# A change to a kernel

A Trainium2 kernel in Tile for eight cores. Each change is traced through the code before it is run; then its result is given, and at the end why.

## The inputs

From the reference program:

~~~python
D_MODEL = 1024
BATCH = 1
SEQ = 256
DEPTH = 2
FOX_HEADS = 8
FOX_DIM = 64
DSA_HEADS = 8
DSA_DIM = 64
IDX_HEADS = 8
IDX_DIM = 32
DSA_MAX_TOPK = 256
RET_HEADS = 4
RET_QK_DIM = 64
RET_V_DIM = 128
RET_CHUNK = 128
Q_BLOCK = 128
FFN_HIDDEN = ((8 * D_MODEL + 3 * 256 - 1) // (3 * 256)) * 256
ROPE_THETA = 10000.0
NORM_EPS = 1e-6
FOX_W = FOX_HEADS * FOX_DIM
DSA_W = DSA_HEADS * DSA_DIM
RET_QK_W = RET_HEADS * RET_QK_DIM
RET_V_W = RET_HEADS * RET_V_DIM
N_BRANCH = 3
IN_SIZES = (FOX_W, FOX_W, FOX_W, FOX_HEADS,
            DSA_W, DSA_DIM, DSA_DIM, IDX_HEADS * IDX_DIM, IDX_DIM, IDX_HEADS,
            RET_QK_W, RET_QK_W, RET_V_W, RET_V_W,
            N_BRANCH * D_MODEL)
IN_COLS = sum(IN_SIZES)
kernel_name = 'hybrid_fox_dsa_retention_block'
_drawn_inputs = setup_float32
def setup_float32(seed: int = 0) -> dict:
    key = jax.random.key(0)
    ks = jax.random.split(key, 17)
    def nrm(k, shape, scale):
        return jax.random.normal(k, shape, jnp.float32) * scale
    res_scale = (2.0 * DEPTH) ** -0.5
    return {
        'x': nrm(ks[0], (BATCH, SEQ, D_MODEL), 1.0),
        'ln1_g': 1.0 + nrm(ks[1], (DEPTH, D_MODEL), 0.05),
        'w_in': nrm(ks[2], (DEPTH, D_MODEL, IN_COLS), D_MODEL ** -0.5),
        'fox_b_f': 3.0 + nrm(ks[3], (DEPTH, FOX_HEADS), 0.5),
        'fox_q_norm': 1.0 + nrm(ks[4], (DEPTH, FOX_DIM), 0.05),
        'fox_k_norm': 1.0 + nrm(ks[5], (DEPTH, FOX_DIM), 0.05),
        'dsa_q_norm': 1.0 + nrm(ks[6], (DEPTH, DSA_DIM), 0.05),
        'dsa_k_norm': 1.0 + nrm(ks[7], (DEPTH, DSA_DIM), 0.05),
        'ret_out_norm': 1.0 + nrm(ks[8], (DEPTH, RET_HEADS, RET_V_DIM), 0.05),
        'w_fox_out': nrm(ks[9], (DEPTH, FOX_W, D_MODEL), FOX_W ** -0.5),
        'w_dsa_out': nrm(ks[10], (DEPTH, DSA_W, D_MODEL), DSA_W ** -0.5),
        'w_ret_out': nrm(ks[11], (DEPTH, RET_V_W, D_MODEL), RET_V_W ** -0.5),
        'w_o': nrm(ks[12], (DEPTH, D_MODEL, D_MODEL), D_MODEL ** -0.5 * res_scale),
        'ln2_g': 1.0 + nrm(ks[13], (DEPTH, D_MODEL), 0.05),
        'w_ffn_in': nrm(ks[14], (DEPTH, D_MODEL, 2 * FFN_HIDDEN), D_MODEL ** -0.5),
        'w_ffn_out': nrm(ks[15], (DEPTH, FFN_HIDDEN, D_MODEL), FFN_HIDDEN ** -0.5 * res_scale),
    }
def setup_float32(seed=0):
    import zlib
    import numpy as np
    out = dict(_drawn_inputs(seed))
    spreads = {}
    factors = {'fox_q_norm': 8.0,
     'fox_k_norm': 8.0,
     'dsa_q_norm': 8.0,
     'dsa_k_norm': 8.0,
     'ret_out_norm': 4.727}
    for name, (base, spread) in spreads.items():
        noise = np.random.default_rng([zlib.crc32(name.encode()), seed]).standard_normal(out[name].shape)
        drawn = base * np.exp(spread * noise) if base else spread * noise
        out[name] = jnp.asarray(drawn.astype(out[name].dtype))
    for name, factor in factors.items():
        out[name] = (out[name] * factor).astype(out[name].dtype)
    return out
def setup_inputs():
    return {k: jnp.asarray(v).astype(jnp.bfloat16) for k, v in setup_float32(0).items()}
~~~

## The kernel

This version passes the check below. Parts that the changes do not touch are left out, as marked.

~~~python
import numpy as np
import concourse.bass as bass
from concourse import mybir
from contextlib import ExitStack
BF, F16, F32 = mybir.dt.bfloat16, mybir.dt.float16, mybir.dt.float32
AL = mybir.AluOpType
AF = mybir.ActivationFunctionType
AX = mybir.AxisListType
ET = mybir.EngineType
CORES = ("core_a", "core_b", "hbm")
NEG = -1.0e30
MARK = -3.0e38
EPS = 1e-6
def input_shard_spec():
    return {
        "x": (None, None, CORES),
        "ln1_g": (None, CORES),
        "ln2_g": (None, CORES),
        "w_fox_out": (None, None, CORES),
        "w_dsa_out": (None, None, CORES),
        "w_ret_out": (None, None, CORES),
        "w_o": (None, None, CORES),
        "w_ffn_out": (None, CORES, None),
    }
def _pack(t):
    off, cols, n = {}, [], 0
    for k, v in t.items():
        off[k] = (n, v.shape[1])
        n += v.shape[1]
        cols.append(v)
    return np.ascontiguousarray(np.concatenate(cols, 1)), off
def _tables():
    import ml_dtypes
    f = np.float32
    def rope(half):
        inv = (f(10000.0) ** (-np.arange(half, dtype=f) / f(half))).astype(f)
        ang = np.arange(256, dtype=f)[:, None] * inv[None, :]
        c, s = np.cos(ang).astype(f), np.sin(ang).astype(f)
        return np.concatenate([c, c], 1), np.concatenate([-s, s], 1)
    c64, s64 = rope(32)
    c32, s32 = rope(16)
    def tok(a):
        return a.reshape(2, 128, -1).transpose(1, 0, 2).reshape(128, -1)
# ... lines 44 to 61 left out
    pc2 = np.zeros((8, 128, 256), f)
    pcb = np.zeros((8, 32, 256), f)
    logg = np.log1p(-(2.0 ** (-5.0 - np.arange(4))))
    for r in range(8):
        h, par = r // 2, r % 2
# ... lines 67 to 70 left out
        pc2[r] = dt_.reshape(2, 128, 128).transpose(1, 0, 2).reshape(128, 256)
        rows = r * 32 + np.arange(32)
        pc1[r, :, 0:32] = np.tile(c32[rows].T, (4, 1))
        pc1[r, :, 32:64] = np.tile(s32[rows].T, (4, 1))
        pcb[r] = np.where(k[None, :] <= rows[:, None], 0.0, NEG)
    return tab1, off1, tab2, off2, idb, tabb, pc1, pc2, pcb.astype(ml_dtypes.bfloat16)
def kernel(tc, ins, outs):
    nc = tc.nc
    out = outs[0]
    G = [list(range(8))]
    V, A, P, T, S = nc.vector, nc.scalar, nc.gpsimd, nc.tensor, nc.sync
# ... lines 82 to 89 left out
    pid = nc.partition_id()
    with ExitStack() as es:
# ... lines 92 to 94 left out
        def ps(name, bank, dt=F32):
            return pp.tile([128, 512 if dt == F32 else 1024], dt, name=name, tag=f"bank{bank}")
        def sb(shape, dt, name):
            return pool.tile(shape, dt, name=name)
        def w_(shape, dt, name):
            two = name in ("gs", "m8")
            return wk.tile(shape, dt, name=name, tag=name, bufs=2 if two else 1)
# ... lines 102 to 104 left out
        glf = sb([128, 2, 2], F32, "glf")
# ... lines 106 to 110 left out
        pc2 = sb([128, 256], F32, "pc2")
# ... lines 112 to 116 left out
        def C(k):
            if k in off1:
                o, n = off1[k]
                return ct1[:, o:o + n]
            o, n = off2[k]
            return ct2[:, o:o + n]
# ... lines 123 to 126 left out
        par = pid % 2
        W = []
        for l in range(2):
            W.append(dict(
                wr=ins["w_in"][l].rearrange("(k p) c -> p k c", p=128), fr=ins["w_ffn_in"][l].rearrange("(k p) c -> p k c", p=128),
                WI=sb([128, 8, 297], BF, f"WI{l}"), WA=sb([128, 8, 512], BF, f"WA{l}"), WB=sb([128, 8, 256], BF, f"WB{l}"),
                WG=sb([128, 8, 384], BF, f"WG{l}"), WF=sb([128, 8, 704], BF, "WF"), WO2=sb([128, 3, 1024], BF, "WO2"),
                WFo=sb([64, 8, 128], BF, f"WFo{l}"), WDo=sb([64, 8, 128], BF, f"WDo{l}"), WRo=sb([128, 4, 128], BF, f"WRo{l}"),
                WO=sb([128, 8, 128], BF, f"WO{l}")))
        WS = [sb([128, 8, 256], BF, f"WS{l}") for l in range(2)]
        def swap_wi(E, l):
            dst = WS[l][:].rearrange("p k (a h d) -> p k a h d", a=8, h=2)
            src = W[l]["WI"][:, :, 0:256].rearrange("p k (a h d) -> p k a h d", a=8, h=2)
            for k in range(8):
                E.tensor_copy(dst[:, k], src[:, k, :, ::-1, :])
        def load_wi(l):
            d = W[l]
            for h in range(2):
                S.dma_start(out=d["WI"][:, h * 4:h * 4 + 4, 0:296], in_=d["wr"][:, h * 4:h * 4 + 4, 2184:2480])
            S.dma_start(out=d["WI"][:, :, 296:297], in_=d["wr"][:, :, bass.ds(pid + 1536, 1)])
        def load_a(l, js):
            d, wr = W[l], W[l]["wr"]
            tab = [(1544, pid), (2056, None), (0, pid), (512, pid), (2480, hp), (2736, hp), (1024, pid), (2120, None)]
            for j in js:
                base, idx = tab[j]
                src = wr[:, :, base:base + 64] if idx is None else wr[:, :, bass.ds(idx * 64 + base, 64)]
                S.dma_start(out=d["WA"][:, :, j * 64:(j + 1) * 64], in_=src)
        def load_g(l):
            d, wr = W[l], W[l]["wr"]
            for b in range(3):
                S.dma_start(out=d["WG"][:, :, b * 128:(b + 1) * 128], in_=wr[:, :, bass.ds(pid * 128 + (4016 + b * 1024), 128)])
        def load_b(l):
            d, wr = W[l], W[l]["wr"]
            S.dma_start(out=d["WB"][:, :, 0:128], in_=wr[:, :, bass.ds(hp * 128 + 2992, 128)])
            S.dma_start(out=d["WB"][:, :, 128:256], in_=wr[:, :, bass.ds(hp * 128 + 3504, 128)])
        def load_o(l, part):
            d = W[l]
            if part == 0:
                S.dma_start(out=d["WFo"][:], in_=ins["w_fox_out"][l].rearrange("(r p) c -> p r c", p=64))
                S.dma_start(out=d["WRo"][:], in_=ins["w_ret_out"][l].rearrange("(r p) c -> p r c", p=128))
            else:
                S.dma_start(out=d["WDo"][:], in_=ins["w_dsa_out"][l].rearrange("(r p) c -> p r c", p=64))
                for h in range(2):
                    S.dma_start(out=d["WO"][:, 4 * h:4 * h + 4], in_=ins["w_o"][l, 512 * h:512 * h + 512].rearrange("(r p) c -> p r c", p=128))
        def load_f(l, h):
            d, fr = W[l], W[l]["fr"]
            for u in range(2):
                S.dma_start(out=d["WF"][:, h * 4:h * 4 + 4, u * 352:u * 352 + 352], in_=fr[:, h * 4:h * 4 + 4, bass.ds(pid * 352 + u * 2816, 352)])
        def load_f2(l):
            d = W[l]
            S.dma_start(out=d["WO2"][:, 0:1, :], in_=ins["w_ffn_out"][l, 0:128].rearrange("(r p) c -> p r c", p=128))
            S.dma_start(out=d["WO2"][:, 1:2, :], in_=ins["w_ffn_out"][l, 128:256].rearrange("(r p) c -> p r c", p=128))
            S.dma_start(out=d["WO2"][0:96, 2, :], in_=ins["w_ffn_out"][l, 256:352, :])
        def gate_load(tile_ap):
            P.memset(tile_ap, 0.0)
        R = dict(
# ... lines 183 to 187 left out
            a20=sb([128, 8, 128], F16, "r_a20"), a21=sb([128, 8, 128], F16, "r_a21"))
        r_out = sb([128, 2, 8, 128], BF, "r_out")
        allbufs = [t[:] for t in R.values()] + [r_out[:]]
        cc = es.enter_context(tc.collective(replica_groups=G, shared_outs=allbufs, sems=26))
        sems = list(cc.sems)
        def xchg(dst, src, pat=None, rearr=None):
            sem = sems.pop(0)
            kw = dict(repeat=pat) if rearr is None else dict(rearrange=rearr)
            inc = cc.remote_dma_broadcast_einops(dst, src, remote_sem=sem, **kw)
            cc.wait_inc(sem, inc, acquire=[dst])
        AGP = "R p f -> S p R f"
        es.enter_context(tc.manual_schedule(engines={ET.PE, ET.Activation, ET.DVE, ET.Pool, ET.SP}))
        S.dma_start(out=xin[:], in_=ins["x"][0].rearrange("(i p) f -> p i f", p=128))
        A.dma_start(out=idb[:], in_=idb_d[:, :])
        A.dma_start(out=gl[:, 0, :], in_=ins["ln1_g"].rearrange("l p -> p l"))
# ... lines 203 to 206 left out
        A.dma_start(out=qk2[:, :, 0, :], in_=ins["dsa_q_norm"][:, :].partition_broadcast(128))
        A.dma_start(out=qk2[:, :, 1, :], in_=ins["dsa_k_norm"][:, :].partition_broadcast(128))
        A.dma_start(out=gl[:, 1, :], in_=ins["ln2_g"].rearrange("l p -> p l"))
        A.dma_start(out=gc2[:, :, 0], in_=ins["fox_q_norm"][:, :].rearrange("l p -> p l"))
        A.dma_start(out=gc2[:, :, 1], in_=ins["fox_k_norm"][:, :].rearrange("l p -> p l"))
# ... lines 212 to 218 left out
        P.memset(nhalf[:], -0.5)
        def warm(n, cols=512):
            dum = ps("dum", 7)
            for _ in range(n):
                T.matmul(dum[:, 0:cols], lhsT=zb[:, 0:128], rhs=zb[:, 0:cols], start=True, stop=True)
# ... lines 224 to 226 left out
        xT = sb([128, 256], F32, "xT0")
        qcol = sb([128, 2, 2], F32, "qcol")
        ronh = sb([128, 2, 128], F32, "ronh")
# ... lines 230 to 240 left out
        def derive_rope(l):
            gsw = qk2[:, l].rearrange("p g (h d) -> p g h d", h=2)[:, :, ::-1, :]
            for i in range(2):
                cv = C("c64")[:, i * 64:(i + 1) * 64].unsqueeze(1).to_broadcast([128, 2, 64])
                P.tensor_tensor(ctr[l][:, i], cv, qk2[:, l], op=AL.mult)
                sv = C("s64")[:, i * 64:(i + 1) * 64].rearrange("p (h d) -> p h d", h=2)
                for g in range(2):
                    P.tensor_tensor(str_[l][:, i, g].rearrange("p (h d) -> p h d", h=2), sv, gsw[:, g], op=AL.mult)
        def derive_misc():
            V.tensor_scalar(qk2[:, :, 0, :], qk2[:, :, 0, :], 0.125, None, op0=AL.mult)
            V.tensor_copy(glf[:, 1, :], gl[:, 1, :])
            V.tensor_scalar(glh[:], glf[:], 0.5, None, op0=AL.mult)
            V.tensor_scalar(qcol[0:64, :, 0], gc2[:, :, 0], 0.125, None, op0=AL.mult)
            V.tensor_copy(qcol[0:64, :, 1], gc2[:, :, 1])
            V.tensor_copy(bff[:], bf2[:, :, 0])
            V.tensor_scalar(ident2[:], idb[:], 2.0, None, op0=AL.mult)
            V.tensor_scalar(ronh[:], ron2[:], 0.5, None, op0=AL.mult)
        def sums(x, s_dst):
            sq = w_([128, 256], F32, "ns_sq")
            for j in range(2):
                A.activation(sq[:, j * 128:(j + 1) * 128], x[:, j * 128:(j + 1) * 128], AF.Square)
            warm(1)
            pt_ = ps("ps_sum", 2)
            for j in range(2):
                T.matmul(pt_[:, j:j + 1], lhsT=sq[:, j * 128:(j + 1) * 128], rhs=onesc[:], start=True, stop=True)
            sm = w_([128, 2], F32, "ns_sm")
            A.activation(sm[:], pt_[:, 0:2], AF.Copy)
            xchg(s_dst[:], sm[:], AGP)
        def rstd_of(s_recv, nm):
            ms = w_([128, 2], F32, "rs_ms")
            V.tensor_reduce(ms[:], s_recv[:].rearrange("p r j -> p j r"), axis=AX.X, op=AL.add)
            var = w_([128, 2], F32, "rs_var")
            V.tensor_scalar(var[:], ms[:], 1.0 / 1024, EPS, op0=AL.mult, op1=AL.add)
            rstd = w_([128, 2], F32, "rstd" + nm)
            P.tensor_tensor(rstd[:], var[:], nhalf[:, 0:2], op=AL.pow)
            return rstd
        def bcast_of(rstd, nm, bank):
            pb = ps("ps_bc", bank)
            for j in range(2):
                T.matmul(pb[:, j * 128:(j + 1) * 128], lhsT=rstd[:, j:j + 1].to_broadcast([128, 128]), rhs=ident, start=True, stop=True)
            rbc = w_([128, 256], F32, "rbc")
            A.activation(rbc[:], pb[:, 0:256], AF.Copy)
            return rbc
        class Soft:
            def __init__(self, nm, st, bk_pt, bk_y, vo, v16):
                self.nm, self.st, self.vo, self.v16 = nm, st, vo, v16
                self.bk_pt, self.bk_y = bk_pt, bk_y
                self.nmx, self.pe, self.rs, self.pn = {}, {}, {}, {}
                self.ptp = self.yps = None
                self.pt = w_([128, 3, 128], F16, "pt" + nm)
                self.y = w_([64, 256], F16, "y" + nm)
            def vmax(self, i):
                n = 128 * (i + 1)
                self.nmx[i] = w_([128, 1], F32, f"nm{self.nm}{i}")
                V.tensor_reduce(self.nmx[i][:], self.st[i][:, 0:n], axis=AX.X, op=AL.max, negate=True)
            def exp(self, i):
                n = 128 * (i + 1)
                self.pe[i] = w_([128, 256], F16, f"pe{self.nm}{i}")
                self.rs[i] = w_([128, 1], F32, f"rs{self.nm}{i}")
                A.activation(self.pe[i][:, 0:n], self.st[i][:, 0:n], AF.Exp, bias=self.nmx[i][:], accum_out=self.rs[i][:])
            def norm(self, i):
                n = 128 * (i + 1)
                ri = w_([128, 1], F32, f"ri{self.nm}{i}")
                V.reciprocal(ri[:], self.rs[i][:])
                self.pn[i] = w_([128, 256], F16, f"pn{self.nm}{i}")
                V.tensor_scalar(self.pn[i][:, 0:n], self.pe[i][:, 0:n], ri[:], None, op0=AL.mult)
            def trans(self, i):
                if self.ptp is None:
                    self.ptp = ps("ptp" + self.nm, self.bk_pt, F16)
                for kt in range(i + 1):
                    b = i + kt
                    T.transpose(self.ptp[:, b * 128:(b + 1) * 128], self.pn[i][:, kt * 128:(kt + 1) * 128], id16[:])
            def cpt(self, i):
                A.activation(self.pt[:, i:2 * i + 1, :], self.ptp[:, i * 128:(2 * i + 1) * 128].rearrange("p (b q) -> p b q", q=128), AF.Copy)
            def pv(self, i):
                if self.yps is None:
                    self.yps = ps("yps" + self.nm, self.bk_y)
                for kt in range(i + 1):
                    T.matmul(self.yps[0:64, i * 128:(i + 1) * 128], lhsT=self.v16[:, kt, self.vo:self.vo + 64], rhs=self.pt[:, i + kt, :],
                             start=(kt == 0), stop=(kt == i))
            def cy(self):
                A.activation(self.y[:], self.yps[0:64, 0:256], AF.Copy)
        hi_t = w_([128, 256], F16, "ns_hi")
        V.tensor_scalar(hi_t[:], xT[:], glf[:, 0, 0:1], None, op0=AL.mult)
        for l in range(2):
            w, r = W[l], R
            hi, lo = r["hi"], r["lo"]
            WI = w["WI"]
            xchg(hi[:], hi_t[:], AGP)
            lo_t = w_([128, 256], F16, "ns_lo")
            V.scalar_tensor_tensor(lo_t[:], xT[:], glf[:, 0, l:l + 1], hi_t[:], op0=AL.mult, op1=AL.subtract)
            sums(xT, r["s1"])
            xchg(lo[:], lo_t[:], AGP)
            gate_load(w["WA"][0:1, 0, 256 * l:256 * l + 1])
            if l == 0:
                load_a(0, (0, 1, 2, 3))
# ... lines 337 to 342 left out
            load_b(l)
            load_g(l)
            load_o(l, 0)
            load_f(l, 0)
            warm(2)
            own = w_([128, 2, 8, 32], F16, "own")
            pK, pQ, pW = ps("pK", 0), ps("pQ", 1), ps("pW", 3)
            if l == 0:
                swap_wi(V, 0)
            V.tensor_copy(own[:, 0], hi[:, :, bass.ds(pid * 32, 32)])
            def idx_pass(q):
                h = (hi, lo)[q]
                st0, sp0 = q == 0, q == 1
                for i in range(2):
                    for k in range(8):
                        T.matmul(pK[:, i * 41:(i + 1) * 41], lhsT=h[:, k, i * 128:(i + 1) * 128], rhs=WI[:, k, 256:297],
                                 start=(st0 and i == 0 and k == 0), stop=(sp0 and i == 1 and k == 7))
                for g in range(2):
                    for k in range(8):
                        T.matmul(pQ[:, g * 32:(g + 1) * 32], lhsT=WI[:, k, g * 128:(g + 1) * 128], rhs=own[:, q, k, :],
                                 start=(st0 and g == 0 and k == 0), stop=False)
                    for k in range(8):
                        T.matmul(pQ[:, 64 + g * 32:64 + (g + 1) * 32], lhsT=WS[l][:, k, g * 128:(g + 1) * 128], rhs=own[:, q, k, :],
                                 start=False, stop=(sp0 and g == 1 and k == 7))
                for k in range(8):
                    T.matmul(pW[0:32, 0:8], lhsT=own[:, q, k, :], rhs=WI[:, k, 288:296], start=(st0 and k == 0), stop=(sp0 and k == 7))
            idx_pass(0)
            rstd = rstd_of(r["s1"], "a")
            if l == 0:
                derive_misc()
# ... lines 373 to 375 left out
            V.tensor_tensor(ckr[:], C("c32").rearrange("p (i d) -> p i d", i=2), rb32, op=AL.mult)
            V.tensor_tensor(skr[:], C("s32").rearrange("p (i d) -> p i d", i=2), rb32, op=AL.mult)
            V.tensor_copy(own[:, 1], lo[:, :, bass.ds(pid * 32, 32)])
            idx_pass(1)
            pKv = pK[:, 0:82].rearrange("p (i c) -> p i c", i=2)
            ka, kb = w_([128, 2, 32], F32, "ka"), w_([128, 2, 32], F32, "kb")
            qa, qb = w_([128, 2, 32], F32, "qa"), w_([128, 2, 32], F32, "qb")
# ... lines 383 to 395 left out
            def proj(bank, c0):
                for i in range(2):
                    for k in range(8):
                        T.matmul(bank[:, i * 128:(i + 1) * 128], lhsT=hi[:, k, i * 128:(i + 1) * 128], rhs=w["WA"][:, k, c0:c0 + 128],
                                 start=(i == 0 and k == 0), stop=(i == 1 and k == 7))
                        yield
            def proj_r():
                for k in range(8):
                    T.matmul(pAr[:, 0:64], lhsT=hi[:, k, bass.ds(par * 128, 128)], rhs=w["WA"][:, k, 256:320], start=(k == 0), stop=False)
                    yield
                for i in range(2):
                    for k in range(8):
                        T.matmul(pAr[:, 64 + i * 64:128 + i * 64], lhsT=hi[:, k, i * 128:(i + 1) * 128], rhs=w["WA"][:, k, 320:384],
                                 start=False, stop=(i == 1 and k == 7))
                        yield
            DT = F32 if l == 0 else F16
            idt = ident if l == 0 else id16[:]
            pAd = ps("pAd", 7)
            dsteps = proj(pAd, 0)
            def fill(st, n):
                for _ in range(n):
                    if next(st, 1) == 1:
                        return
            pkt = ps("pkt", 2)
            for i in range(2):
                T.transpose(pkt[:, i * 128:(i + 1) * 128], ik4[:, i].rearrange("p a d -> p (a d)"), ident)
            ikT = w_([128, 256], F32, "ikT")
            A.activation(ikT[:], pkt[:, 0:256], AF.Copy)
            rj = [rstd[:, i:i + 1] for i in range(2)]
            z = w_([128, 2], F32, "z")
# ... lines 426 to 429 left out
            A.activation(ez[:], az[:], AF.Exp, scale=-1.0)
            if l == 0:
                derive_rope(0)
            if l == 1:
                fill(dsteps, 4)
            piw = ps("piw", 4)
            T.matmul(piw[:, 0:8], lhsT=C("e")[0:32, :], rhs=iw[:], start=True, stop=True)
            iwt = w_([128, 2, 4], F32, "iwt")
            V.tensor_tensor(iwt[:], piw[:, 0:8].rearrange("p (g a) -> p g a", g=2), C("hsel").rearrange("p (g a) -> p g a", g=2), op=AL.mult)
            iws = w_([128, 2], F32, "iws")
# ... lines 440 to 442 left out
                V.tensor_scalar(epw[:, g], C("ep"), iws[:, g:g + 1], None, op0=AL.mult)
            V.tensor_scalar(lq[:], ez[:], -0.257, 0.95, op0=AL.mult, op1=AL.add)
            V.tensor_tensor(lz[:], lq[:], ez[:], op=AL.mult)
            if l == 0:
                warm(1)
            pS = [ps("pS0", 3), ps("pS1", 6)]
            rel = [w_([128, 256], F32, f"rel{g}") for g in range(2)]
            for g in range(2):
                T.matmul(pS[g][:, 0:256], lhsT=bd[:, g].rearrange("p a q -> p (a q)"), rhs=ikT[:], start=True, stop=True)
            A.activation(rel[0][:], pS[0][:, 0:256], AF.Relu)
            A.activation(ey[:], lz[:], AF.Exp, scale=-1.0)
            V.tensor_scalar(rel[1][:], pS[1][:, 0:256], 0.0, None, op0=AL.max)
            V.scalar_tensor_tensor(ey[:], ez[:], 1.0, ey[:], op0=AL.add, op1=AL.mult)
# ... lines 456 to 469 left out
            def nrm_sq(f, bank):
                for i in range(2):
                    for g in range(2):
                        A.activation(qsq[:], bank[:, i * 128 + g * 64:i * 128 + (g + 1) * 64], AF.Square, scale=rj[i], accum_out=ss[f][:, i, g:g + 1])
            def nrm_pow(f):
                P.tensor_scalar(ss[f][:], ss[f][:], 1.0 / 64, EPS, op0=AL.mult, op1=AL.add)
                P.tensor_tensor(ss[f][:], ss[f][:], nhalf[:, 0:4].rearrange("p (i g) -> p i g", i=2), op=AL.pow)
                P.tensor_tensor(fs[f][:], ss[f][:], rstd[:].unsqueeze(2).to_broadcast([128, 2, 2]), op=AL.mult)
            def halves(ap):
                return ap.rearrange("p a (h d) -> p a h d", h=2)
# ... lines 480 to 493 left out
            pAr = ps("pAr", 5)
            fill(proj_r(), 99)
            ro = w_([128, 1], F32, "ro")
            A.activation(ro[:], rstd[:, bass.ds(par, 1)], AF.Copy)
            Ar = w_([128, 3, 64], F32, "Ar")
            for i in range(3):
                A.activation(Ar[:, i], pAr[:, i * 64:(i + 1) * 64], AF.Copy, scale=ro[:] if i == 0 else rj[i - 1])
            t1r = w_([128, 3, 64], F32, "t1r")
# ... lines 502 to 510 left out
            def d_rope(n, a):
                def go():
                    h = lambda x: x.rearrange("p (h d) -> p h d", h=2)
                    if n == 0:
                        V.tensor_tensor(h(t2[:, 1, a]), h(Ad[:, 1, a])[:, ::-1, :], h(str_[l][:, 1, a]), op=AL.mult)
                    elif n == 1:
                        V.tensor_tensor(t1[:, 1, a], Ad[:, 1, a], ctr[l][:, 1, a], op=AL.mult)
                    else:
                        V.tensor_tensor(t1[:, 1, a], t1[:, 1, a], t2[:, 1, a], op=AL.add)
                return go
# ... lines 521 to 562 left out
            for i in range(2):
                for g in range(2):
                    A.activation(Af[:, i, g * 64:g * 64 + 64], pAf[:, i * 128 + g * 64:i * 128 + (g + 1) * 64], AF.Copy, scale=fs[1][:, i, g:g + 1])
            sF = [None, ps("sF1", 3)]
            def decay(i):
                n = 128 * (i + 1)
                for e in range(2):
                    T.matmul(sF[i][:, 0:n], lhsT=lfh[:, e, 0:1].to_broadcast([128, 128]), rhs=negU16[:, 0:n], start=(e == 0), stop=False)
                    if i == 1:
                        T.matmul(sF[i][:, 128:256], lhsT=lfh[:, e, 1:2].to_broadcast([128, 128]), rhs=negU16[:, 0:128], start=False, stop=False)
                T.matmul(sF[i][:, i * 128:n], lhsT=idb[:], rhs=mskb, start=False, stop=False)
            decay(1)
            pTf = ps("pTf", 4, DT)
            qkf = w_([64, 512], DT, f"qkf{l}")
            for a in range(2):
                for i in range(2):
# ... lines 579 to 585 left out
            for i in range(2):
                for a in range(2):
                    T.transpose(pTd[0:64, a * 256 + i * 128:a * 256 + (i + 1) * 128], Ads[:, i, a], idt)
            for i in (1, 0):
                n = 128 * (i + 1)
                T.matmul(sF[i][:, 0:n], lhsT=qkf[:, i * 128:(i + 1) * 128], rhs=qkf[:, 256:256 + n], start=False, stop=True)
            A.activation(qkd[:], pTd[0:64, 0:512], AF.Copy)
            th = w_([128, 3, 256], F32, "th")
            gbank = [5, 7, 7]
            pG = [None] * 3
            def gate_steps(b):
                pG[b] = ps(f"pG{b}", gbank[b])
                for k in range(8):
                    T.matmul(pG[b][:, 0:256], lhsT=w["WG"][:, k, b * 128:(b + 1) * 128], rhs=hi[:, k, :], start=(k == 0), stop=(k == 7))
                    yield
            def gate_mm(b):
                fill(gate_steps(b), 99)
            def gate(b):
                gs = w_([128, 256], F32, "gs")
                V.tensor_tensor(gs[:], pG[b][:, 0:256], rbc[:], op=AL.mult)
                A.activation(th[:, b, :], gs[:], AF.Tanh, scale=0.5)
            prT = ps("prT", 2, F16)
            for i in range(3):
                T.transpose(prT[0:64, i * 128:(i + 1) * 128], Ar16[:, i], id16[:])
# ... lines 610 to 620 left out
            fx.vmax(1)
            fx.vmax(0)
            rv16 = w_([128, 2, 128], F16, "rv16")
            for i in range(2):
                A.activation(rv16[:, i, :], pBk[:, i * 128:(i + 1) * 128], AF.Copy, scale=rj[i])
            fx.exp(1)
            fx.exp(0)
            zg = w_([128, 128], F32, "zg")
            A.activation(zg[:], pBk[:, 256:384], AF.Copy, scale=ro[:])
            tg = w_([128, 128], F32, "tg")
            A.activation(tg[:], zg[:], AF.Tanh, scale=0.5)
            sg = w_([128, 128], F32, "sg")
            P.tensor_tensor(zg[:], zg[:], ronh[:, l], op=AL.mult)
            P.tensor_tensor(sg[:], tg[:], zg[:], op=AL.mult)
            P.tensor_tensor(sg[:], sg[:], zg[:], op=AL.add)
            pAT = ps("pAT", 5)
            for k in range(2):
                T.matmul(pAT[:, k * 128:(k + 1) * 128], lhsT=rT[:, 128 + k * 128:256 + k * 128], rhs=rT[:, 0:128], start=True, stop=True)
            at = w_([128, 2, 128], F16, "at")
            V.tensor_tensor(at[:], pAT[:, 0:256].rearrange("p (k q) -> p k q", k=2), pc2[:].rearrange("p (k q) -> p k q", k=2), op=AL.mult)
            fx.norm(1)
            fx.norm(0)
            gsteps = gate_steps(1)
            fill(gsteps, 4)
            for i in (1, 0):
                n = 128 * (i + 1)
                for j in range(4):
                    T.matmul(sD[i][:, 0:n], lhsT=selb[:, j, :], rhs=r["mk"][:, i * 4 + j, 0:n], start=False, stop=(j == 3))
            ds_ = Soft("d", sD, 0, 3, 64, v16)
            fx.trans(1)
            fx.trans(0)
            fx.cpt(1)
            fx.cpt(0)
            pO = ps("pO", 2)
            for k in range(2):
                T.matmul(pO[:, 256:384], lhsT=at[:, k, :], rhs=rv16[:, k, :], start=(k == 0), stop=(k == 1))
            osq = w_([128, 128], F32, "osq")
            oss = w_([128, 1], F32, "oss")
            ds_.vmax(1)
            ds_.vmax(0)
            A.activation(osq[:], pO[:, 256:384], AF.Square, accum_out=oss[:])
            V.tensor_scalar(oss[:], oss[:], 1.0 / 128, EPS, op0=AL.mult, op1=AL.add)
            orr = w_([128, 1], F32, "orr")
            P.tensor_tensor(orr[:], oss[:], nhalf[:, 0:1], op=AL.pow)
            fx.pv(1)
            fx.pv(0)
            ds_.exp(1)
            ds_.exp(0)
            fx.cy()
            xchg(r["yf"][:], fx.y[:], AGP)
            fill(gsteps, 99)
            ds_.norm(1)
            ds_.norm(0)
            yr = w_([128, 128], F16, "yr")
            V.scalar_tensor_tensor(yr[:], pO[:, 256:384], orr[:], sg[:], op0=AL.mult, op1=AL.mult)
            ds_.trans(1)
            ds_.trans(0)
            ds_.cpt(1)
            ds_.cpt(0)
            pyr = ps("pyr", 6, F16)
            T.transpose(pyr[:, 0:128], yr[:], id16[:])
            yrT = w_([128, 128], F16, "yrT")
            A.activation(yrT[:], pyr[:, 0:128], AF.Copy)
            xchg(r["yr"][:], yrT[:], AGP)
            ds_.pv(1)
            ds_.pv(0)
            ds_.cy()
            xchg(r["yd"][:], ds_.y[:], AGP)
            gate_load(w["WF"][0:1, 4, 0:1])
            load_f(l, 1)
            gate(1)
            gate_mm(0)
            gate(0)
            gate_mm(2)
            gate(2)
            pf = ps("pf", 6)
            for k in range(8):
                T.matmul(pf[:, 0:256], lhsT=w["WFo"][:, k, :], rhs=r["yf"][:, k, :], start=(k == 0), stop=(k == 7))
            mf = w_([128, 256], F32, "mf")
            V.scalar_tensor_tensor(mf[:], th[:, 0, :], 1.0, pf[:, 0:256], op0=AL.add, op1=AL.mult)
            pr = ps("pr", 2)
            for i in range(2):
                for k in range(4):
                    T.matmul(pr[:, i * 128:(i + 1) * 128], lhsT=w["WRo"][:, k, :], rhs=r["yr"][:, 2 * k + i, :], start=(i == 0 and k == 0), stop=(i == 1 and k == 3))
            mr = w_([128, 256], F32, "mr")
            V.scalar_tensor_tensor(mr[:], th[:, 2, :], 1.0, pr[:, 0:256], op0=AL.add, op1=AL.mult)
            V.tensor_tensor(mf[:], mf[:], mr[:], op=AL.add)
            md = w_([128, 256], F32, "md")
            mg = w_([128, 256], F16, "mg")
            pd = [ps("pd0", 1), ps("pd1", 4)]
            for i in range(2):
                c = slice(i * 128, (i + 1) * 128)
                for k in range(8):
                    T.matmul(pd[i][:, 0:128], lhsT=w["WDo"][:, k, :], rhs=r["yd"][:, k, c], start=(k == 0), stop=(k == 7))
                V.scalar_tensor_tensor(md[:, c], th[:, 1, c], 1.0, pd[i][:, 0:128], op0=AL.add, op1=AL.mult)
                V.tensor_tensor(mg[:, c], md[:, c], mf[:, c], op=AL.add)
            xchg(r["m"][:], mg[:], AGP)
            warm(9)
            h2_t = w_([128, 256], F16, "ns_hi")
            x1 = sb([128, 256], F32, f"x1_{l}")
            po = [ps("po0", 3), ps("po1", 5)]
# ... lines 722 to 724 left out
                    T.matmul(po[i][:, 0:128], lhsT=w["WO"][:, k, :], rhs=r["m"][:, k, c], start=(k == 0), stop=(k == 7))
                V.scalar_tensor_tensor(x1[:, c], po[i][:, 0:128], 0.5, xT[:, c], op0=AL.mult, op1=AL.add)
                V.tensor_scalar(h2_t[:, c], x1[:, c], glf[:, 1, l:l + 1], None, op0=AL.mult)
            xchg(r["h2"][:], h2_t[:], AGP)
            sums(x1, r["s2"])
            gate_load(w["WO2"][0:1, 0, 0:1])
            load_f2(l)
# ... lines 732 to 751 left out
            def up_mm(dst, i, q):
                for k in range(8):
                    T.matmul(dst[:, 0:352], lhsT=r["h2"][:, k, i * 128:(i + 1) * 128], rhs=w["WF"][:, k, q * 352:(q + 1) * 352], start=(k == 0), stop=(k == 7))
            def act_g(i):
                tt = w_([128, 352], F32, f"tt{i}")
                A.activation(tt[:], pg[i][:, 0:352], AF.Tanh, scale=rh[:, i:i + 1])
                w1 = w_([128, 352], F32, f"w1{i}")
                V.scalar_tensor_tensor(w1[:], tt[:], 1.0, pg[i][:, 0:352], op0=AL.add, op1=AL.mult)
                V.scalar_tensor_tensor(hh[i][:], pu[i][:, 0:352], r2[:, i:i + 1], w1[:], op0=AL.mult, op1=AL.mult)
            def trans(i):
                pth = ps(f"pth{i}", 3, F16)
                for c in range(3):
                    n = 128 if c < 2 else 96
                    T.transpose(pth[0:n, c * 128:(c + 1) * 128], hh[i][:, c * 128:c * 128 + n], id16[:])
                A.activation(hT[i][:, 0:2, :], pth[:, 0:256].rearrange("p (c q) -> p c q", c=2), AF.Copy)
                V.tensor_copy(hT[i][0:96, 2, :], pth[0:96, 256:384])
# ... lines 768 to 796 left out
            if l == 0:
                x2 = sb([128, 256], F32, "x2_0")
                hi_t = w_([128, 256], F16, "ns_hi")
                for i in range(2):
                    c = slice(i * 128, (i + 1) * 128)
                    for k in range(8):
                        T.matmul(px[i][:, 0:128], lhsT=id16[:], rhs=r[f"a2{i}"][:, k, :], start=(k == 0), stop=(k == 7))
                    if i == 0:
                        warm(2)
                    V.scalar_tensor_tensor(hi_t[:, c], px[i][:, 0:128], glh[:, 0, 1:2], xg[:, c], op0=AL.mult, op1=AL.add)
                    V.scalar_tensor_tensor(x2[:, c], px[i][:, 0:128], 0.5, x1[:, c], op0=AL.mult, op1=AL.add)
                xT = x2
            else:
                ob = [sb([128, 128], BF, f"ob{i}") for i in range(2)]
                for i in range(2):
                    T.matmul(px[i][:, 0:128], lhsT=x1[:, i * 128:(i + 1) * 128], rhs=ident2[:], start=True, stop=False)
# ... lines 813 to 819 left out
~~~

## The check

Each version is built for the chip and then run in the instruction-level simulator with its race detector on. The run must end, and the outputs must be finite and agree with the reference within bounds. A version can fail by a data race, a semaphore race, a deadlock, NaN or inf, wrong values, a read of memory that it has not written, or a refusal by the build. The simulator fills memory that was never written with NaN and refuses most reads of bytes that still belong to an earlier tile. Tile gives a tile its slot at its first write; tiles of one tag take their slots in the order in which the code first writes them, while other ready work may be reordered; a deadlock over slots is found when the kernel is built. The race detector takes semaphore waits and drains, with what follows from them, as order. Queue order serves between TensorE's matmuls and transposes, except in the row-tile case below; on another engine it does not order a compute instruction's write after an earlier compute instruction's read, whatever the distance. It also counts as data races, when nothing orders them, two engines on one PSUM bank and 32-partition quadrant, reads included; two matmuls from different row tiles of one tiling mode into one bank and quadrant; and two Pool instructions in which different Q7 cores both read or both write the same 16 partitions, the cores being counted from each operand's start partition. A wait on an engine's compute instruction covers its earlier compute instructions. Most reads of SBUF or PSUM bytes last written under another tensor's name are refused, padding included.

## Change 1, to the kernel above

~~~diff
--- before.py
+++ after.py
@@ -188,7 +188,7 @@
             a20=sb([128, 8, 128], F16, "r_a20"), a21=sb([128, 8, 128], F16, "r_a21"))
         r_out = sb([128, 2, 8, 128], BF, "r_out")
         allbufs = [t[:] for t in R.values()] + [r_out[:]]
-        cc = es.enter_context(tc.collective(replica_groups=G, shared_outs=allbufs, sems=26))
+        cc = es.enter_context(tc.collective(replica_groups=G, shared_outs=allbufs, sems=33))
         sems = list(cc.sems)
         def xchg(dst, src, pat=None, rearr=None):
             sem = sems.pop(0)
@@ -326,11 +326,12 @@
             w, r = W[l], R
             hi, lo = r["hi"], r["lo"]
             WI = w["WI"]
-            xchg(hi[:], hi_t[:], AGP)
-            lo_t = w_([128, 256], F16, "ns_lo")
-            V.scalar_tensor_tensor(lo_t[:], xT[:], glf[:, 0, l:l + 1], hi_t[:], op0=AL.mult, op1=AL.subtract)
-            sums(xT, r["s1"])
-            xchg(lo[:], lo_t[:], AGP)
+            if l == 0:
+                xchg(hi[:], hi_t[:], AGP)
+                lo_t = w_([128, 256], F16, "ns_lo")
+                V.scalar_tensor_tensor(lo_t[:], xT[:], glf[:, 0, l:l + 1], hi_t[:], op0=AL.mult, op1=AL.subtract)
+                sums(xT, r["s1"])
+                xchg(lo[:], lo_t[:], AGP)
             gate_load(w["WA"][0:1, 0, 256 * l:256 * l + 1])
             if l == 0:
                 load_a(0, (0, 1, 2, 3))
@@ -343,20 +344,18 @@
             load_b(l)
             load_g(l)
             load_o(l, 0)
-            load_f(l, 0)
             warm(2)
             own = w_([128, 2, 8, 32], F16, "own")
             pK, pQ, pW = ps("pK", 0), ps("pQ", 1), ps("pW", 3)
             if l == 0:
                 swap_wi(V, 0)
-            V.tensor_copy(own[:, 0], hi[:, :, bass.ds(pid * 32, 32)])
-            def idx_pass(q):
+            def idx_k(q, i):
                 h = (hi, lo)[q]
+                for k in range(8):
+                    T.matmul(pK[:, i * 41:(i + 1) * 41], lhsT=h[:, k, i * 128:(i + 1) * 128], rhs=WI[:, k, 256:297],
+                             start=(q == 0 and i == 0 and k == 0), stop=(q == 1 and i == 1 and k == 7))
+            def idx_q(q):
                 st0, sp0 = q == 0, q == 1
-                for i in range(2):
-                    for k in range(8):
-                        T.matmul(pK[:, i * 41:(i + 1) * 41], lhsT=h[:, k, i * 128:(i + 1) * 128], rhs=WI[:, k, 256:297],
-                                 start=(st0 and i == 0 and k == 0), stop=(sp0 and i == 1 and k == 7))
                 for g in range(2):
                     for k in range(8):
                         T.matmul(pQ[:, g * 32:(g + 1) * 32], lhsT=WI[:, k, g * 128:(g + 1) * 128], rhs=own[:, q, k, :],
@@ -366,7 +365,16 @@
                                  start=False, stop=(sp0 and g == 1 and k == 7))
                 for k in range(8):
                     T.matmul(pW[0:32, 0:8], lhsT=own[:, q, k, :], rhs=WI[:, k, 288:296], start=(st0 and k == 0), stop=(sp0 and k == 7))
-            idx_pass(0)
+            V.tensor_copy(own[:, 0], hi[:, :, bass.ds(pid * 32, 32)])
+            if l == 0:
+                idx_k(0, 0)
+            else:
+                idx_k(0, 0)
+                warm(1)
+                idx_k(1, 0)
+                warm(1)
+            idx_k(0, 1)
+            idx_q(0)
             rstd = rstd_of(r["s1"], "a")
             if l == 0:
                 derive_misc()
@@ -376,7 +384,10 @@
             V.tensor_tensor(ckr[:], C("c32").rearrange("p (i d) -> p i d", i=2), rb32, op=AL.mult)
             V.tensor_tensor(skr[:], C("s32").rearrange("p (i d) -> p i d", i=2), rb32, op=AL.mult)
             V.tensor_copy(own[:, 1], lo[:, :, bass.ds(pid * 32, 32)])
-            idx_pass(1)
+            if l == 0:
+                idx_k(1, 0)
+            idx_k(1, 1)
+            idx_q(1)
             pKv = pK[:, 0:82].rearrange("p (i c) -> p i c", i=2)
             ka, kb = w_([128, 2, 32], F32, "ka"), w_([128, 2, 32], F32, "kb")
             qa, qb = w_([128, 2, 32], F32, "qa"), w_([128, 2, 32], F32, "qb")
@@ -419,6 +430,12 @@
             pkt = ps("pkt", 2)
             for i in range(2):
                 T.transpose(pkt[:, i * 128:(i + 1) * 128], ik4[:, i].rearrange("p a d -> p (a d)"), ident)
+            piw = ps("piw", 4)
+            T.matmul(piw[:, 0:8], lhsT=C("e")[0:32, :], rhs=iw[:], start=True, stop=True)
+            if l == 1:
+                fill(dsteps, 6)
+            else:
+                warm(1)
             ikT = w_([128, 256], F32, "ikT")
             A.activation(ikT[:], pkt[:, 0:256], AF.Copy)
             rj = [rstd[:, i:i + 1] for i in range(2)]
@@ -430,10 +447,6 @@
             A.activation(ez[:], az[:], AF.Exp, scale=-1.0)
             if l == 0:
                 derive_rope(0)
-            if l == 1:
-                fill(dsteps, 4)
-            piw = ps("piw", 4)
-            T.matmul(piw[:, 0:8], lhsT=C("e")[0:32, :], rhs=iw[:], start=True, stop=True)
             iwt = w_([128, 2, 4], F32, "iwt")
             V.tensor_tensor(iwt[:], piw[:, 0:8].rearrange("p (g a) -> p g a", g=2), C("hsel").rearrange("p (g a) -> p g a", g=2), op=AL.mult)
             iws = w_([128, 2], F32, "iws")
@@ -443,12 +456,12 @@
                 V.tensor_scalar(epw[:, g], C("ep"), iws[:, g:g + 1], None, op0=AL.mult)
             V.tensor_scalar(lq[:], ez[:], -0.257, 0.95, op0=AL.mult, op1=AL.add)
             V.tensor_tensor(lz[:], lq[:], ez[:], op=AL.mult)
-            if l == 0:
-                warm(1)
             pS = [ps("pS0", 3), ps("pS1", 6)]
             rel = [w_([128, 256], F32, f"rel{g}") for g in range(2)]
             for g in range(2):
                 T.matmul(pS[g][:, 0:256], lhsT=bd[:, g].rearrange("p a q -> p (a q)"), rhs=ikT[:], start=True, stop=True)
+            if l == 1:
+                fill(dsteps, 4)
             A.activation(rel[0][:], pS[0][:, 0:256], AF.Relu)
             A.activation(ey[:], lz[:], AF.Exp, scale=-1.0)
             V.tensor_scalar(rel[1][:], pS[1][:, 0:256], 0.0, None, op0=AL.max)
@@ -494,7 +507,9 @@
             pAr = ps("pAr", 5)
             fill(proj_r(), 99)
             ro = w_([128, 1], F32, "ro")
+            rho = w_([128, 1], F32, "rho")
             A.activation(ro[:], rstd[:, bass.ds(par, 1)], AF.Copy)
+            A.activation(rho[:], rstd[:, bass.ds(par, 1)], AF.Copy, scale=0.5)
             Ar = w_([128, 3, 64], F32, "Ar")
             for i in range(3):
                 A.activation(Ar[:, i], pAr[:, i * 64:(i + 1) * 64], AF.Copy, scale=ro[:] if i == 0 else rj[i - 1])
@@ -563,6 +578,19 @@
             for i in range(2):
                 for g in range(2):
                     A.activation(Af[:, i, g * 64:g * 64 + 64], pAf[:, i * 128 + g * 64:i * 128 + (g + 1) * 64], AF.Copy, scale=fs[1][:, i, g:g + 1])
+            th = w_([128, 3, 256], F32, "th")
+            gbank = [5, 7, 7]
+            pG = [None] * 3
+            def gate_steps(b):
+                pG[b] = ps(f"pG{b}", gbank[b])
+                for k in range(8):
+                    T.matmul(pG[b][:, 0:256], lhsT=w["WG"][:, k, b * 128:(b + 1) * 128], rhs=hi[:, k, :], start=(k == 0), stop=(k == 7))
+                    yield
+            def gate(b):
+                gs = w_([128, 256], F32, "gs")
+                V.tensor_tensor(gs[:], pG[b][:, 0:256], rbc[:], op=AL.mult)
+                A.activation(th[:, b, :], gs[:], AF.Tanh, scale=0.5)
+            g1 = gate_steps(1)
             sF = [None, ps("sF1", 3)]
             def decay(i):
                 n = 128 * (i + 1)
@@ -572,6 +600,7 @@
                         T.matmul(sF[i][:, 128:256], lhsT=lfh[:, e, 1:2].to_broadcast([128, 128]), rhs=negU16[:, 0:128], start=False, stop=False)
                 T.matmul(sF[i][:, i * 128:n], lhsT=idb[:], rhs=mskb, start=False, stop=False)
             decay(1)
+            fill(g1, 4)
             pTf = ps("pTf", 4, DT)
             qkf = w_([64, 512], DT, f"qkf{l}")
             for a in range(2):
@@ -586,24 +615,11 @@
             for i in range(2):
                 for a in range(2):
                     T.transpose(pTd[0:64, a * 256 + i * 128:a * 256 + (i + 1) * 128], Ads[:, i, a], idt)
+            fill(g1, 4)
             for i in (1, 0):
                 n = 128 * (i + 1)
                 T.matmul(sF[i][:, 0:n], lhsT=qkf[:, i * 128:(i + 1) * 128], rhs=qkf[:, 256:256 + n], start=False, stop=True)
             A.activation(qkd[:], pTd[0:64, 0:512], AF.Copy)
-            th = w_([128, 3, 256], F32, "th")
-            gbank = [5, 7, 7]
-            pG = [None] * 3
-            def gate_steps(b):
-                pG[b] = ps(f"pG{b}", gbank[b])
-                for k in range(8):
-                    T.matmul(pG[b][:, 0:256], lhsT=w["WG"][:, k, b * 128:(b + 1) * 128], rhs=hi[:, k, :], start=(k == 0), stop=(k == 7))
-                    yield
-            def gate_mm(b):
-                fill(gate_steps(b), 99)
-            def gate(b):
-                gs = w_([128, 256], F32, "gs")
-                V.tensor_tensor(gs[:], pG[b][:, 0:256], rbc[:], op=AL.mult)
-                A.activation(th[:, b, :], gs[:], AF.Tanh, scale=0.5)
             prT = ps("prT", 2, F16)
             for i in range(3):
                 T.transpose(prT[0:64, i * 128:(i + 1) * 128], Ar16[:, i], id16[:])
@@ -621,101 +637,101 @@
             fx.vmax(1)
             fx.vmax(0)
             rv16 = w_([128, 2, 128], F16, "rv16")
-            for i in range(2):
-                A.activation(rv16[:, i, :], pBk[:, i * 128:(i + 1) * 128], AF.Copy, scale=rj[i])
+            A.activation(rv16[:], pBk[:, 0:256].rearrange("p (i d) -> p i d", i=2), AF.Copy)
             fx.exp(1)
             fx.exp(0)
+            tg = w_([128, 128], F32, "tg")
+            A.activation(tg[:], pBk[:, 256:384], AF.Tanh, scale=rho[:])
             zg = w_([128, 128], F32, "zg")
             A.activation(zg[:], pBk[:, 256:384], AF.Copy, scale=ro[:])
-            tg = w_([128, 128], F32, "tg")
-            A.activation(tg[:], zg[:], AF.Tanh, scale=0.5)
             sg = w_([128, 128], F32, "sg")
-            P.tensor_tensor(zg[:], zg[:], ronh[:, l], op=AL.mult)
-            P.tensor_tensor(sg[:], tg[:], zg[:], op=AL.mult)
-            P.tensor_tensor(sg[:], sg[:], zg[:], op=AL.add)
+            P.tensor_tensor(sg[:], zg[:], ronh[:, l], op=AL.mult)
+            P.scalar_tensor_tensor(sg[:], tg[:], 1.0, sg[:], op0=AL.add, op1=AL.mult)
             pAT = ps("pAT", 5)
             for k in range(2):
                 T.matmul(pAT[:, k * 128:(k + 1) * 128], lhsT=rT[:, 128 + k * 128:256 + k * 128], rhs=rT[:, 0:128], start=True, stop=True)
             at = w_([128, 2, 128], F16, "at")
-            V.tensor_tensor(at[:], pAT[:, 0:256].rearrange("p (k q) -> p k q", k=2), pc2[:].rearrange("p (k q) -> p k q", k=2), op=AL.mult)
+            for k in range(2):
+                V.scalar_tensor_tensor(at[:, k, :], pAT[:, k * 128:(k + 1) * 128], rj[k], pc2[:, k * 128:(k + 1) * 128], op0=AL.mult, op1=AL.mult)
             fx.norm(1)
             fx.norm(0)
-            gsteps = gate_steps(1)
-            fill(gsteps, 4)
             for i in (1, 0):
                 n = 128 * (i + 1)
                 for j in range(4):
                     T.matmul(sD[i][:, 0:n], lhsT=selb[:, j, :], rhs=r["mk"][:, i * 4 + j, 0:n], start=False, stop=(j == 3))
             ds_ = Soft("d", sD, 0, 3, 64, v16)
-            fx.trans(1)
-            fx.trans(0)
-            fx.cpt(1)
-            fx.cpt(0)
+            g0 = gate_steps(0)
+            ds_.vmax(1)
+            ds_.vmax(0)
             pO = ps("pO", 2)
             for k in range(2):
                 T.matmul(pO[:, 256:384], lhsT=at[:, k, :], rhs=rv16[:, k, :], start=(k == 0), stop=(k == 1))
             osq = w_([128, 128], F32, "osq")
             oss = w_([128, 1], F32, "oss")
-            ds_.vmax(1)
-            ds_.vmax(0)
             A.activation(osq[:], pO[:, 256:384], AF.Square, accum_out=oss[:])
+            ds_.exp(1)
+            ds_.exp(0)
             V.tensor_scalar(oss[:], oss[:], 1.0 / 128, EPS, op0=AL.mult, op1=AL.add)
             orr = w_([128, 1], F32, "orr")
             P.tensor_tensor(orr[:], oss[:], nhalf[:, 0:1], op=AL.pow)
+            fx.trans(1)
+            fx.trans(0)
+            fill(g0, 3)
+            ds_.norm(1)
+            ds_.norm(0)
+            fx.cpt(1)
+            fx.cpt(0)
+            yr = w_([128, 128], F16, "yr")
+            V.scalar_tensor_tensor(yr[:], pO[:, 256:384], orr[:], sg[:], op0=AL.mult, op1=AL.mult)
             fx.pv(1)
             fx.pv(0)
-            ds_.exp(1)
-            ds_.exp(0)
-            fx.cy()
-            xchg(r["yf"][:], fx.y[:], AGP)
-            fill(gsteps, 99)
-            ds_.norm(1)
-            ds_.norm(0)
-            yr = w_([128, 128], F16, "yr")
-            V.scalar_tensor_tensor(yr[:], pO[:, 256:384], orr[:], sg[:], op0=AL.mult, op1=AL.mult)
             ds_.trans(1)
             ds_.trans(0)
             ds_.cpt(1)
             ds_.cpt(0)
+            fx.cy()
+            xchg(r["yf"][:], fx.y[:], AGP)
             pyr = ps("pyr", 6, F16)
             T.transpose(pyr[:, 0:128], yr[:], id16[:])
+            fill(g0, 2)
             yrT = w_([128, 128], F16, "yrT")
-            A.activation(yrT[:], pyr[:, 0:128], AF.Copy)
-            xchg(r["yr"][:], yrT[:], AGP)
             ds_.pv(1)
             ds_.pv(0)
             ds_.cy()
             xchg(r["yd"][:], ds_.y[:], AGP)
-            gate_load(w["WF"][0:1, 4, 0:1])
-            load_f(l, 1)
+            A.activation(yrT[:], pyr[:, 0:128], AF.Copy)
+            xchg(r["yr"][:], yrT[:], AGP)
+            gate_load(w["WF"][0:1, 0, 0:1])
+            load_f(l, 0)
             gate(1)
-            gate_mm(0)
+            fill(g0, 99)
             gate(0)
-            gate_mm(2)
+            fill(gate_steps(2), 99)
             gate(2)
             pf = ps("pf", 6)
             for k in range(8):
                 T.matmul(pf[:, 0:256], lhsT=w["WFo"][:, k, :], rhs=r["yf"][:, k, :], start=(k == 0), stop=(k == 7))
             mf = w_([128, 256], F32, "mf")
             V.scalar_tensor_tensor(mf[:], th[:, 0, :], 1.0, pf[:, 0:256], op0=AL.add, op1=AL.mult)
-            pr = ps("pr", 2)
-            for i in range(2):
-                for k in range(4):
-                    T.matmul(pr[:, i * 128:(i + 1) * 128], lhsT=w["WRo"][:, k, :], rhs=r["yr"][:, 2 * k + i, :], start=(i == 0 and k == 0), stop=(i == 1 and k == 3))
+            md = w_([128, 256], F32, "md")
             mr = w_([128, 256], F32, "mr")
-            V.scalar_tensor_tensor(mr[:], th[:, 2, :], 1.0, pr[:, 0:256], op0=AL.add, op1=AL.mult)
-            V.tensor_tensor(mf[:], mf[:], mr[:], op=AL.add)
-            md = w_([128, 256], F32, "md")
             mg = w_([128, 256], F16, "mg")
             pd = [ps("pd0", 1), ps("pd1", 4)]
+            pr = [ps("pr0", 2), ps("pr1", 3)]
             for i in range(2):
                 c = slice(i * 128, (i + 1) * 128)
                 for k in range(8):
                     T.matmul(pd[i][:, 0:128], lhsT=w["WDo"][:, k, :], rhs=r["yd"][:, k, c], start=(k == 0), stop=(k == 7))
                 V.scalar_tensor_tensor(md[:, c], th[:, 1, c], 1.0, pd[i][:, 0:128], op0=AL.add, op1=AL.mult)
-                V.tensor_tensor(mg[:, c], md[:, c], mf[:, c], op=AL.add)
-            xchg(r["m"][:], mg[:], AGP)
-            warm(9)
+                V.tensor_tensor(mf[:, c], md[:, c], mf[:, c], op=AL.add)
+                for k in range(4):
+                    T.matmul(pr[i][:, 0:128], lhsT=w["WRo"][:, k, :], rhs=r["yr"][:, 2 * k + i, :], start=(k == 0), stop=(k == 3))
+                V.scalar_tensor_tensor(mr[:, c], th[:, 2, c], 1.0, pr[i][:, 0:128], op0=AL.add, op1=AL.mult)
+                V.tensor_tensor(mg[:, c], mf[:, c], mr[:, c], op=AL.add)
+                xchg(r["m"][:, :, c], mg[:, c], AGP)
+            gate_load(w["WF"][0:1, 4, 0:1])
+            load_f(l, 1)
+            warm(6)
             h2_t = w_([128, 256], F16, "ns_hi")
             x1 = sb([128, 256], F32, f"x1_{l}")
             po = [ps("po0", 3), ps("po1", 5)]
@@ -725,7 +741,7 @@
                     T.matmul(po[i][:, 0:128], lhsT=w["WO"][:, k, :], rhs=r["m"][:, k, c], start=(k == 0), stop=(k == 7))
                 V.scalar_tensor_tensor(x1[:, c], po[i][:, 0:128], 0.5, xT[:, c], op0=AL.mult, op1=AL.add)
                 V.tensor_scalar(h2_t[:, c], x1[:, c], glf[:, 1, l:l + 1], None, op0=AL.mult)
-            xchg(r["h2"][:], h2_t[:], AGP)
+                xchg(r["h2"][:, :, c], h2_t[:, c], AGP)
             sums(x1, r["s2"])
             gate_load(w["WO2"][0:1, 0, 0:1])
             load_f2(l)
@@ -797,15 +813,20 @@
             if l == 0:
                 x2 = sb([128, 256], F32, "x2_0")
                 hi_t = w_([128, 256], F16, "ns_hi")
+                lo_t = w_([128, 256], F16, "ns_lo")
                 for i in range(2):
                     c = slice(i * 128, (i + 1) * 128)
                     for k in range(8):
                         T.matmul(px[i][:, 0:128], lhsT=id16[:], rhs=r[f"a2{i}"][:, k, :], start=(k == 0), stop=(k == 7))
                     if i == 0:
-                        warm(2)
+                        warm(3)
                     V.scalar_tensor_tensor(hi_t[:, c], px[i][:, 0:128], glh[:, 0, 1:2], xg[:, c], op0=AL.mult, op1=AL.add)
+                    xchg(hi[:, :, c], hi_t[:, c], AGP)
                     V.scalar_tensor_tensor(x2[:, c], px[i][:, 0:128], 0.5, x1[:, c], op0=AL.mult, op1=AL.add)
+                    V.scalar_tensor_tensor(lo_t[:, c], x2[:, c], glf[:, 0, 1:2], hi_t[:, c], op0=AL.mult, op1=AL.subtract)
+                    xchg(lo[:, :, c], lo_t[:, c], AGP)
                 xT = x2
+                sums(xT, r["s1"])
             else:
                 ob = [sb([128, 128], BF, f"ob{i}") for i in range(2)]
                 for i in range(2):
~~~

### Trace

1. Hunks in order. `sems` 26 to 33. Layer-top `hi`, `lo` and `s1` sends become layer 0 only. `load_f(l, 0)` leaves the layer top. `idx_pass` splits into `idx_k`, `idx_q`; in layer 1 q=1, i=0 runs early (banks 0, 1, 3; `warm` in 7). `piw` (bank 4) and the `dsteps` fills move. `rho` is new. Gate helpers move up; `g1` fills bank 7 earlier. `rv16` loses its scale and `at` gains it; `tg` and `sg` are reformed. The fox and dsa tails are reordered, with `g0` in bank 5 filled piecemeal. `pr` splits into banks 2 and 3. `m` and `h2` go out in halves, and WF loads move. The end of layer 0 sends `hi`/`lo` halves and `s1`.

2. Semaphores: are there enough pops? Layer 0 gains one for `m` and one for `h2`; layer 1 the same: four. Layer 1's `hi` and `lo` become two halves each: two more. `s1` keeps its count. The old list served with at most 26, so at most 32 of 33 are popped. Each `xchg` still pops its own semaphore, so no two waits share one. One or more are spare.

3. Can a half of `hi` for layer 1 land on a core still reading layer 0's `hi`? The sender has passed the px matmuls on `a20`, so it holds every core's `a20`. Each core sends that after the FFN, which follows `m`. `mg` half 0 needs `mr`, which reads `th[:, 2, c]`, written by `gate(2)` from all of `pG2`; those eight matmuls read the last of `hi`. A wait on PE covers its earlier `proj` reads, and V's `own` copies precede V's `mr`. `lo` and `s1` are last read earlier still. The causal chain closes it.

4. `m` and `h2` halves: layer 1's `m` send follows receipt of layer 1's `hi`, sent after each core's layer 0 FFN, past every read of old `m` and `h2`. `po[i]` reads `r["m"][:, k, c]`, exactly the half that `xchg(r["m"][:, :, c], ...)` acquired. Both halves of `h2` are acquired before `up_mm`. No stale half is left.

5. Accumulation in pK. Layer 1: (0,0) k=0 has start and clears bank 0's bits; its last k accumulates in columns 0..40; (1,0) adds there; (0,1) finds columns 41..81 clear and overwrites; (1,1) adds and ends with stop. Layer 0 runs (0,0), (0,1), (1,0), (1,1). Starts inside pQ and pW are as before, in other banks. The Trainium skill's PSUM page permits one first flag with later disjoint columns overwriting on clear bits. The two `warm(1)` calls use bank 7 before `dsteps` makes its first write to pAd. The sums hold.

6. Does `warm` strike a live bank 7 tile? In layer 0 `warm(1)` beside `piw` comes before any printed `fill(dsteps, ...)`. In layer 1 fills of 6 and 4 make ten of 16 matmuls, with no printed warm between; the rest is consumed in omitted code. `g1` yields 4 + 4, so all eight pG1 matmuls issue before the second score group, k=0 with start and k=7 with stop. The next printed bank 7 writer is `gate_steps(2)`, after `gate(1)` reads pG1. Omitted lines between `decay(1)` and `fx.vmax` choose sF0's and pTd's banks; if one were 7 a slot cycle would follow, but nothing printed shows that.

7. Bank 5: pAT is read by the two V instructions writing `at`, before `fill(g0, 3)`. Fills 3, 2 and the remaining 3 make eight, then `gate(0)` reads; po1 takes the bank afterwards. Would `fx.pv` need bank 5 between? Its bank is an argument in the omitted constructor. The same holds for `fx.trans` against pO in bank 2. These two are open.

8. Remaining banks: pO (2) is read by `osq` then by `yr`, ordered through `oss` and `orr`, so ACT and V do not meet. pr0 (2) follows `yr`. yps of dsa (3) is read by `cy`, then pr1, then po0 after `mr` half 1. pyr (6) is read by `yrT` before pf. pd uses 1 and 4 as before. `warm(6)` follows `gate(2)`. Every printed release precedes the next first write in code order.

9. Retention arithmetic. pAT's partition is the key within block k, and `rj[k]` is rstd for that key; rv16 row has the same key. Moving the factor from `rv16` to `at` leaves the product unchanged. `rho` = 0.5·rstd at `par`, so `tg` = tanh(0.5·ro·pBk), as before. `sg` = (tg + 1)·zg·ronh equals tg·z + z. Unscaled rv16 is of order one, well inside fp16. The V instruction has one PSUM tensor and one SBUF tensor. The Pool instruction has SBUF operands only, all at partition 0; the Trainium skill does not say whether Pool has scalar_tensor_tensor, so legality there is likely but not proved.

10. `rho` is written by ACT under its own name before `tg`. `iw` is now read before four omitted lines following `z`; its writer is omitted, most plausibly with `qa` and `qb` earlier. `lo_t` at the layer end computes x2·g − hi_t, with both halves written before each send; `sums` runs after both halves of x2.

11. WF: `gate_load` writes [0, 0, 0], which `load_f(l, 0)` overwrites (k 0..3, columns 0..703); [0, 4, 0] is overwritten by `load_f(l, 1)`. All eight k are loaded before `up_mm`. Layer 1's WF takes the shared slot at its memset, after layer 0's `up_mm` readers, which sit earlier in code. Pool reaches the memset behind the `yr` send, which needs nothing from WF. No cycle.

12. Tail order on PE and ACT: `ds_.exp` needs `ds_.vmax`, which needs the selb matmuls, all earlier. `fx.trans` needs `fx.norm`, earlier. `ds_.trans` writes bank 0 after `ds_.norm`. `pyr` needs `yr`, which needs `orr` and `sg`, earlier on V and Pool. `ds_.pv` needs `ds_.cpt`, earlier on ACT. The printed queues drain in order.

13. `mf` is updated in place with md, then `mg` = mf + mr: the same three terms, and `yr` index 2k + i is unchanged.

14. Weighing: no printed fault. The riskiest new access is the early half send into `hi`; `gate(2)` feeding `mr` and then `m` closes it. What remains is a slot cycle over the omitted fox banks against early pG1, pG0 or pO, then a build refusal. The forecast is a pass.

Verdict before the run: it passes the check (chance of passing: 75 in 100).

### Result

The version was refused by the build.

~~~text
ValueError: I-742: Engine Pool is invalid for TensorScalarPtr instruction. Must be DVE. A scalar_tensor_tensor runs only on the Vector engine (DVE), and the compiler refuses the program. Use nc.vector.scalar_tensor_tensor
~~~

## Trying a fix

The message says that a scalar_tensor_tensor, named TensorScalarPtr there, was issued on Pool and that only DVE may run it. The change sets this off with `P.scalar_tensor_tensor(sg[:], tg[:], 1.0, sg[:], op0=AL.add, op1=AL.mult)`, which folds the old Pool multiply and add into one instruction. Step 9 took its legality as likely; the build refuses it. Every other printed scalar_tensor_tensor is on `V`. The repair has to form (tg + 1)·sg on an engine that accepts it. Moving the single line to `V` keeps the fusion, while splitting it on Pool would put back an instruction that the change removed. Its operands are all in SBUF from partition 0, and the Pool multiply by `ronh` before it stays, since tensor_tensor is legal there.

~~~diff
--- before.py
+++ after.py
@@ -647,5 +647,5 @@
             sg = w_([128, 128], F32, "sg")
             P.tensor_tensor(sg[:], zg[:], ronh[:, l], op=AL.mult)
-            P.scalar_tensor_tensor(sg[:], tg[:], 1.0, sg[:], op0=AL.add, op1=AL.mult)
+            V.scalar_tensor_tensor(sg[:], tg[:], 1.0, sg[:], op0=AL.add, op1=AL.mult)
             pAT = ps("pAT", 5)
             for k in range(2):
~~~

DVE accepts the instruction, and the same in-place form already runs there for `ey`. It now waits for `tg` on ACT and the `ronh` product on Pool; both need only `fx.vmax`, `fx.exp` and projections that come earlier, so no cycle arises. The values are unchanged, and `yr` reads `sg` on the same engine. The remaining risk is a second fault hidden by the early refusal: a slot cycle over the omitted fox banks, or a race in the half sends. Chance of passing: 76 in 100.

The patched version passed the check.

The run confirms that the refusal came from the engine of that one line. Nothing else in the change stopped the check, so the feared slot cycle and races did not show; the patched version was not run on a chip. The patch cures the fault and keeps the fused form. It gives up having that step on Pool: DVE's queue gains one instruction, placed before `at`, which waits for ACT and Pool. No other printed line needs the mend.

## Why change 1 failed

The deciding rule comes from the message: engine and operation must match, and for this operation only the Vector engine is allowed. Where the operands lie, their shapes and the order of the accesses play no part. Before the change these lines were protected because Pool formed `sg` with `tensor_tensor` alone, and every printed `scalar_tensor_tensor` stood on `V`.

On a chip. The build refuses this version, so no program exists and nothing reaches a chip.

The trace in hindsight. Step 9 reached the line and ended with "legality there is likely but not proved". It noted operands in SBUF at partition 0, but engine support is a separate question. Step 14 then wrote "no printed fault" and dropped that open point.

The printed code gave a warning, though not a proof: before the change Pool's printed compute work is `memset`, `tensor_tensor` and `tensor_scalar`. The added line is the first of its kind on `P`. Only the builder's engine rule settles it.

Step 14 put a slot cycle first among the remaining risks. The patched version keeps the same banks and the same order of first writes, and no such cycle stopped it. The semaphore recount in step 2 holds: six added sends on at most 26 make at most 32 of 33. Step 10 is loose where it has both halves of `lo_t` written before each send: the first half is sent before the second is written, and each send reads only its own half. The refusal does not turn on this.

To carry over. When a change fuses Pool `tensor_tensor` steps into one instruction, check that the fused operation is allowed on Pool at all: `scalar_tensor_tensor` is refused there and belongs on the Vector engine. An operation first seen on an engine stays an open risk in the verdict until a rule settles it.
